# A change to a kernel

A Trainium2 kernel in raw Bass. Each change is traced through the code before it is run; then its result is given, and at the end why.

## The inputs

From the reference program:

~~~python
D_MODEL = 1024
BATCH = 1
SEQ = 1024
DEPTH = 2
DEC_BATCH = 1
DEC_SEQ = 256
PAST_LEN = 128
N_MIXERS = 2
N_ATTN_LAYERS = (DEPTH + 1) // 2
N_SSM_LAYERS = DEPTH // 2
GROUP_PATTERNS = ((128, 1), (512, 4), (2048, 16))
N_ATT_GROUPS = len(GROUP_PATTERNS)
HEADS_PER_GROUP = 16
HEAD_DIM = 64
ATT_WIDTH = HEADS_PER_GROUP * HEAD_DIM
ATT_IN_COLS = N_ATT_GROUPS * 3 * ATT_WIDTH + ATT_WIDTH
ROPE_THETA = 10000.0
SSM_WIDTH = D_MODEL
SSM_GROUP = 16
SSM_GROUPS = SSM_WIDTH // SSM_GROUP
SSM_STATE = 64
SSM_CHUNK = 128
DT_MIN = 0.001
DT_MAX = 0.1
NORM_EPS = 1e-6
kernel_name = "hybrid_dilated_attn_s5_encoder"
~~~

The reference program's inputs, by name, type and shape:

~~~text
x_prompt: float32 [1, 1024, 1024]
x_sample: float32 [1, 256, 1024]
attn_norm: float32 [1, 1024]
attn_w_in: float32 [1, 1024, 10240]
attn_w_out: float32 [1, 1024, 1024]
ssm_norm: float32 [1, 1024]
ssm_w_in: float32 [1, 1024, 2048]
ssm_a_re: float32 [1, 2, 64, 64]
ssm_a_im: float32 [1, 2, 64, 64]
ssm_log_step: float32 [1, 2, 64]
ssm_b_re: float32 [1, 2, 64, 64, 16]
ssm_b_im: float32 [1, 2, 64, 64, 16]
ssm_c_re: float32 [1, 2, 64, 16, 64]
ssm_c_im: float32 [1, 2, 64, 16, 64]
ssm_d: float32 [1, 1024]
ssm_w_glu: float32 [1, 1024, 1024]
ssm_b_glu: float32 [1, 1024]
ssm_w_out: float32 [1, 1024, 1024]
final_norm: float32 [1024]
~~~

## The kernel

This version passes the check below. Parts that the changes do not touch are left out, as marked.

~~~python
import math
from contextlib import ExitStack, contextmanager
import concourse.bass as bass
from concourse import mybir
F32 = mybir.dt.float32
F32R = mybir.dt.float32r
ALU = mybir.AluOpType
ACT = mybir.ActivationFunctionType
AX = mybir.AxisListType
P = 128
D = 1024
KT = D // P
PROMPT, SAMPLE = 1024, 256
TOK = PROMPT + SAMPLE
TILES = TOK // P
PT = PROMPT // P
GROUPS = 3
HEADS = 16
HD = 64
PAIRS = HEADS // 2
UNITS = GROUPS * PAIRS
DILATION = (1, 4, 16)
# ... lines 23 to 27 left out
SG, SC, SS = 64, 16, 64
L = 8
NC = TOK // L
PC, SCH = PROMPT // L, SAMPLE // L
GB = 8
NB = SG // GB
SCOLS = NC + 3
SAMPLE_AT = PC + 2
TWO_PI = 6.283185307179586
POWER_TASKS = 2 * NB
POWER_END = [L * 2 * (t + 1) + L * 6 * (t + 1) + max(t + 1 - NB, 0) for t in range(POWER_TASKS)]
# ... lines 39 to 74 left out
class Mem:
# ... lines 76 to 78 left out
    def sb(self, name, shape, dt=F32):
        return self.ctx.enter_context(self.nc.sbuf_tensor(f"{self.stage}_{name}", shape, dt))
    def ps(self, name, shape):
        return self.ctx.enter_context(self.nc.psum_tensor(f"{self.stage}_{name}", shape, F32))
    def sem(self, name):
        self.sems.append(self.nc.alloc_semaphore(f"{self.stage}_{name}"))
        return self.sems[-1]
# ... lines 86 to 89 left out
        for sem in Mem.zeroed:
# ... lines 91 to 114 left out
def norm_stage(nc, x, gain, ident_d, hT):
    hi, lo = hT
    with ExitStack() as ctx:
# ... lines 118 to 121 left out
        g = m.sb("gain", [P, D])
        ident = m.sb("ident", [P, P])
# ... lines 124 to 128 left out
        const_in = m.sem("const_in")
        x_in = [m.sem(f"x_in{b}") for b in range(2)]
# ... lines 131 to 199 left out
        self.eng, self.sem, self.n = eng, sem, 0
# ... lines 201 to 206 left out
def discretize(pool, do, wait_inv, tiles, bits, dec):
# ... lines 208 to 217 left out
    def reduce(x, period, parts):
        do(pool.tensor_scalar(q1, x, 1.0 / period, ROUND, ALU.mult, ALU.add))
        do(pool.tensor_scalar(k, q1, ROUND, None, ALU.subtract))
        src = x
        for part, dst in zip(parts, (q2, q3, r)[-len(parts):]):
            fused(dst, k, -part, src, ALU.mult, ALU.add)
            src = dst
# ... lines 225 to 294 left out
K_TILE, Q_TILE, V_TILE = range(3)
def chunk_slot(c):
    return (CHUNK_MMS * (c + 1) - 1) // PER_SLOT
def attend_stage(nc, w_att, w_z, shared, tables, masks_d, ident_d, hT, o_scratch, st_scratch, a, ab_d, decay_d,
                 seeds, placed_d):
    with ExitStack() as ctx:
        m = Mem(nc, ctx, "att")
        raw, wh, wl, pj = shared
        rope = m.sb("rope", [P, 2, TOK])
        mask = m.sb("mask", [P, MASK_COLS])
        ident = m.sb("ident", [P, P])
# ... lines 306 to 321 left out
        st = m.sb("stats", [P, 2, TILES, HEADS, 2])
# ... lines 323 to 325 left out
        const_in = m.sem("const_in")
        raw_in = [m.sem(f"raw_in{b}") for b in range(2)]
        w_hi, w_lo = m.sem("w_hi"), m.sem("w_lo")
# ... lines 329 to 356 left out
        def _(sp):
            def raw_load(n):
# ... lines 359 to 361 left out
                src = w_att[n // 3, n % 3] if n < 3 * UNITS else w_z[n - 3 * UNITS]
# ... lines 363 to 371 left out
            def by_class(sb, dram, g, done):
                if g == 1:
                    v = dram[0:PROMPT].rearrange("(a p r) c -> a p r c", a=2, r=4)
                    for a in range(2):
                        sp.dma_start(v[a], sb[:, a:PT:2, :]).then_inc(done, 16)
                elif g == 2:
                    v = dram[0:PROMPT].rearrange("(l i b) c -> b l i c", i=PT, b=2)
                    for b in range(2):
                        sp.dma_start(v[b], sb[64 * b:64 * b + 64, 0:PT, :]).then_inc(done, 16)
                else:
                    v = dram[0:PROMPT].rearrange("(h i p) c -> h p i c", h=2, p=P)
                    for h in range(2):
                        sp.dma_start(v[h], sb[:, 4 * h:4 * h + 4, :]).then_inc(done, 16)
# ... lines 385 to 388 left out
                for b in range(own):
                    sp.dma_start(v[b], sb[rows * b:rows * b + rows, PT:TILES, :]).then_inc(done, 16)
# ... lines 391 to 411 left out
            sp.dma_start(rope[:], tables).then_inc(const_in, 16)
            sp.dma_start(mask[:], masks_d).then_inc(const_in, 16)
            sp.dma_start(ident[:], ident_d).then_inc(const_in, 16)
# ... lines 415 to 441 left out
        def _(pool):
            def powers(task):
                kind, b = divmod(task, NB)
                base = POWER_END[task - 1] if task else 0
                ar, ai = (ab[:, j, b * GB:(b + 1) * GB].unsqueeze(2).to_broadcast([P, GB, SC]) for j in range(2))
                steps = 0
                def put(n, src):
                    nonlocal steps
                    fwd, bwd = ((L - 1 - n, n), (n - 1, L - n))[kind]
                    for rows, at in ((slice(0, 64), fwd), (slice(64, P), bwd)):
                        if base + steps:
                            pool.wait_ge(pool_step, base + steps)
                        pool.tensor_copy(place[rows, :, :, at], src[rows]).then_inc(pool_step, 1)
# ... lines 455 to 457 left out
                if kind == 0:
# ... lines 459 to 461 left out
                    pool.wait_ge(pool_step, base + 4)
# ... lines 463 to 473 left out
                for n in range(1, L + kind):
                    old = seed[:] if n == 1 else power[:, (n - 1) % 2]
                    new = power[:, n % 2]
                    if base + steps:
                        pool.wait_ge(pool_step, base + steps)
                    for j, (x, y) in enumerate(((0, ar), (1, ai), (1, ar), (0, ai))):
                        pool.tensor_tensor(prod[:, j], old[:, x], y, ALU.mult).then_inc(pool_step, 1)
                    pool.wait_ge(pool_step, base + steps + 4)
# ... lines 482 to 486 left out
                    pool.wait_ge(pool_step, base + steps)
# ... lines 488 to 494 left out
            pool.wait_ge(const_in, 48)
# ... lines 496 to 506 left out
        def _(act):
            def split_hi(n):
                act.wait_ge(raw_in[n % 2], 16 * (n // 2 + 1))
                if n >= 3:
                    act.wait_ge(chunk_done, 3 * (n - 2))
                act.copy(wh[:, n % 3], raw[:, n % 2]).then_inc(w_hi, 1)
            def exps(n):
# ... lines 514 to 517 left out
                for b, i, (_, w, _, _) in tiles:
                    for h in range(2):
                        head = 2 * (unit % PAIRS) + h
                        act.wait_ge(masked, 4 * n + 2 * b + h + 1)
                        act.activation(pr[:, b, h, 0:w], pr[:, b, h, 0:w], ACT.Exp, bias=st[:, g % 2, i, head, 0:1],
                                       scale=-1.0, accum_out=st[:, g % 2, i, head, 1:2]).then_inc(expd, 1)
            def o_evac(n):
# ... lines 525 to 529 left out
                dst, src = o_sb[:, unit % 2], po[:, 0:2 * P]
                if g == 0:
                    dst = dst[:, 2 * P * j:2 * P * (j + 1)]
                elif 2 * j >= PT:
                    dst = dst[:, PROMPT:TOK].rearrange("p (l r) -> p r l", r=DILATION[g])
                    src = src.rearrange("p (r l) -> p r l", r=DILATION[g])
                elif g == 1:
                    dst = dst[:, 0:PROMPT].rearrange("p (l r) -> p r l", r=4)[:, j]
                else:
                    dst = dst[:, 0:PROMPT].rearrange("p (l r) -> p r l", r=16)[:, 4 * j:4 * j + 4]
                    src = src.rearrange("p (r l) -> p r l", r=4)
                act.copy(dst, src).then_inc(o_out, 1)
            def chunk_evac(unit, c):
# ... lines 543 to 552 left out
                dst, src = t[:, 1 if which == Q_TILE else 0], pj[:, part]
                if which == V_TILE:
                    dst, src = to_class_order(dst, src, g, lo, n)
                else:
                    dst, src = dst[:, lo:lo + n], src[:, 0:n]
                act.copy(dst, src).then_inc(chunk_out, 1)
# ... lines 559 to 590 left out
        def _(dve):
            def split_lo(n):
                dve.wait_ge(w_hi, n + 1)
                dve.tensor_tensor(wl[:, n % 3], raw[:, n % 2], f(wh[:, n % 3]), ALU.subtract).then_inc(w_lo, 1)
# ... lines 595 to 609 left out
            def turn_evac(n):
# ... lines 611 to 614 left out
                whole = [all(k == P for _, k, _ in w[3]) for _, _, w in tiles]
# ... lines 616 to 645 left out
            dve.wait_ge(const_in, 48)
# ... lines 647 to 670 left out
        def _(pe):
# ... lines 672 to 708 left out
            def value_turn(unit):
                blocks = value_blocks(unit // PAIRS)
                pe.wait_ge(const_in, 48)
# ... lines 712 to 717 left out
            def project(unit, a, b):
                for x in range(a, min(b, 9 * CHUNK_MMS)):
# ... lines 720 to 723 left out
                    if r == 0:
                        if c % 3 == 0:
                            pe.wait_ge(w_lo, 3 * unit + which + 1)
# ... lines 727 to 751 left out
def combine_stage(nc, w_z, shared, ident_d, select_d, hT, o_scratch, st_scratch, y_scratch, placed_f, f_scratch, next_w, early):
    GH = GROUPS * HEADS
    FT = 2 * NB
    NCH = len(CHUNKS)
    with ExitStack() as ctx:
        m = Mem(nc, ctx, "comb")
        raw, wh, wl, zb = shared
        fpre = m.sb("fpre", [P, 2, 2, 4, P])
        ft = m.sb("ft", [P, 4, 2, P])
        st = m.sb("stats", [P, TILES, GROUPS, HEADS, 2])
# ... lines 762 to 766 left out
        ident = m.sb("ident", [P, P])
# ... lines 768 to 778 left out
        const_in, sel_in, sel_out = m.sem("const_in"), m.sem("sel_in"), m.sem("sel_out")
        raw_in = [m.sem(f"raw_in{b}") for b in range(2)]
# ... lines 781 to 783 left out
        w_hi, w_lo, z_done, gated, shares, exps = (
            m.sem(n) for n in ("w_hi", "w_lo", "z_done", "gated", "shares", "exps"))
        c_turned, c_hi, c_lo, cleared, spread, scaled, added, y_done = (
            m.sem(n) for n in ("c_turned", "c_hi", "c_lo", "cleared", "spread", "scaled", "added", "y_done"))
        y_stored = [m.sem(f"y_stored{c}") for c in range(NCH)]
# ... lines 789 to 794 left out
        def _(sp):
            def w_load(n):
                if n >= 4:
                    sp.wait_ge(w_lo, n - 3)
                sp.dma_start(raw[:, n % 2], w_z[n]).then_inc(raw_in[n % 2], 16)
            def o_load(n):
                if n >= 2:
                    sp.wait_ge(y_done, NCH * (n - 1))
# ... lines 803 to 809 left out
            def f_store(q):
                b, h = divmod(q, 2)
                sp.wait_ge(f_out, 2 * (q + 1))
                sp.dma_start(f_scratch[b, :, 4 * h:4 * h + 4], ft[:]).then_inc(f_stored, 16)
            def y_store(n):
                for c, (lo, cnt) in enumerate(CHUNKS):
                    sp.wait_ge(y_done, NCH * n + c + 1)
                    sp.dma_start(y_scratch[lo // P:(lo + cnt) // P, :, n].rearrange("i p t -> p i t"),
                                 y[:, lo:lo + cnt].rearrange("p (i t) -> p i t", t=P)).then_inc(y_stored[c], 16)
            for g in range(GROUPS):
                sp.dma_start(st[:, :, g].rearrange("p i h s -> p i (h s)"),
                             st_scratch[g].rearrange("(i p) c -> p i c", p=P)).then_inc(const_in, 16)
            sp.dma_start(ident[:], ident_d).then_inc(const_in, 16)
# ... lines 823 to 842 left out
            for k in range(EARLY_W):
                sp.dma_start(early[:, k], next_w[:, k]).then_inc(early_in, 16)
# ... lines 845 to 847 left out
            for c in range(NCH):
                sp.wait_ge(y_stored[c], 16 * KT)
        @block.scalar
        def _(act):
            def w_split(n):
                act.wait_ge(raw_in[n % 2], 16 * (n // 2))
                if n >= 4:
                    act.wait_ge(z_done, NCH * (n - 3))
                act.copy(wh[:, n % 3], raw[:, n % 2]).then_inc(w_hi, 1)
            def gates(n, c):
# ... lines 858 to 860 left out
                if n >= 2:
                    act.wait_ge(y_done, NCH * (n - 2) + c + 1)
# ... lines 863 to 875 left out
            act.copy(select[:], select_raw).then_inc(sel_out, 1)
            act.wait_ge(cleared, 1)
            for c, (lo, cnt) in enumerate(CHUNKS):
                act.wait_ge(c_turned, c + 1)
                act.copy(ch[:, lo:lo + cnt], bc[0:GH, c, 0:cnt]).then_inc(c_hi, 1)
# ... lines 881 to 889 left out
        def _(dve):
            dve.wait_ge(const_in, 64)
            dve.tensor_tensor(top[:], st[:, :, 0, :, 0], st[:, :, 1, :, 0], ALU.min).then_inc(shares, 1)
            dve.wait_ge(shares, 1)
            dve.tensor_tensor(total[:], top[:], st[:, :, 2, :, 0], ALU.min).then_inc(shares, 1)
# ... lines 895 to 897 left out
            for g in range(GROUPS):
                dve.tensor_tensor(share[:, :, g], top[:], st[:, :, g, :, 0], ALU.subtract).then_inc(shares, 1)
            dve.wait_ge(exps, 1)
            for g in range(GROUPS):
                dve.tensor_tensor(share[:, :, g], part[:, :, g], st[:, :, g, :, 1], ALU.mult).then_inc(shares, 1)
# ... lines 903 to 929 left out
        def _(pool):
            def w_split(n):
                pool.wait_ge(w_hi, n - 1)
                pool.tensor_tensor(wl[:, n % 3], raw[:, n % 2], f(wh[:, n % 3]), ALU.subtract).then_inc(w_lo, 1)
            pool.memset(f(both[0:P]), 0.0).then_inc(cleared, 1)
            w_split(2)
            for n in range(KT):
                if n >= 1 and n + 2 < KT:
                    w_split(n + 2)
                for c, (lo, cnt) in enumerate(CHUNKS):
                    pool.wait_ge(added, 2 * (NCH * n + c + 1))
                    pool.wait_ge(gated, NCH * n + c + 1)
                    if n >= 1:
                        pool.wait_ge(y_stored[c], 16 * n)
                    pool.tensor_tensor(y[:, lo:lo + cnt], o[:, n % 2, 0, lo:lo + cnt], gate[:, n % 2, lo:lo + cnt],
                                       ALU.mult).then_inc(y_done, 1)
        @block.tensor
        def _(pe):
# ... lines 948 to 957 left out
            def f_turn(q):
                if q == 0:
                    pe.wait_ge(const_in, 64)
# ... lines 961 to 966 left out
            def turn_shares():
                pe.wait_ge(const_in, 64)
                pe.wait_ge(shares, SHARES)
                for c, (lo, cnt) in enumerate(CHUNKS):
                    for i in range(lo // P, (lo + cnt) // P):
                        last = pe.transpose(bc[0:GH, c, i * P - lo:(i + 1) * P - lo],
                                            share[:, i].rearrange("p g h -> p (g h)"), ident[:])
                    last.then_inc(c_turned, 1)
            for n in range(1, KT):
                if n >= 2:
                    pe.wait_ge(w_lo, n - 1)
                for c, (lo, cnt) in enumerate(CHUNKS):
                    pe.wait_ge(gated, NCH * (n - 1) + c + 1)
                    cols = slice(lo, lo + cnt)
# ... lines 981 to 989 left out
                        for ready in range(c - 1, NCH if c == NCH - 1 else c):
                            spread_shares(0, ready)
                    else:
                        spread_shares(n - 1, c)
                    if turns_after(n, c) is not None:
                        f_turn(turns_after(n, c))
            for c in range(NCH):
# ... lines 997 to 1003 stand in the diff
        more = m.sb("raw", [P, EARLY_W, D])
        wh = m.sb("wh", [P, KT, D], F32R)
        wl = m.sb("wl", [P, KT, D], F32R)
        yt = m.sb("yt", [P, 2, KT, P])
        yh = m.sb("yh", [P, 2, KT, P], F32R)
        yl = m.sb("yl", [P, 2, KT, P], F32R)
        xr = m.sb("x", [P, D])
        s = m.sb("sum", [P, 2, D])
        hn = m.sb("hn", [P, D])
        assert nc.sbuf_base <= EARLY_AT
        junk = early[:, 0]
        g = m.sb("gain", [P, D])
        eps = m.sb("eps", [P, 1])
        ss, rms = (m.sb(n, [P, TILES]) for n in ("sumsq", "rms"))
        rinv = m.sb("rinv", [P, 6, TILES])
# ... lines 1019 to 1025 stand in the diff
        y_hi, y_lo, summed, added, squared, rooted, inverted, normed, turned, h_hi, h_lo = (
            m.sem(n) for n in ("y_hi", "y_lo", "summed", "added", "squared", "rooted", "inverted", "normed", "turned",
                               "h_hi", "h_lo"))
        block = ctx.enter_context(m.block())
        def raw(k):
            k = k % SLOTS_W
            return early[:, k] if k < EARLY_W else more[:, k - EARLY_W]
# ... lines 1033 to 1035 left out
        def _(sp):
            def y_load(i):
                if i >= 2:
                    sp.wait_ge(y_lo, i - 1)
                sp.dma_start(yt[:, i % 2], src[i]).then_inc(y_in[i % 2], 16)
            def x_load(i):
                sp.dma_start(xr[:], res[i * P:(i + 1) * P, :]).then_inc(x_in, 16)
            def w_load(k):
                if k >= SLOTS_W:
                    j = k - SLOTS_W
                    sp.wait_ge(w_lo[j % 2], j // 2 + 1)
                sp.dma_start(raw(k), w_d[:, k]).then_inc(raw_in[k], 16)
            y_load(0)
            for k in range(EARLY_W, SLOTS_W):
                w_load(k)
            x_load(0)
            for k in range(SLOTS_W, KT):
                w_load(k)
# ... lines 1054 to 1059 stand in the diff
                sp.wait_ge(added, i + 1)
# ... lines 1061 to 1066 stand in the diff
        def _(act):
            def tile_hi(i):
                act.wait_ge(y_in[i % 2], 16 * (i // 2 + 1))
                if i >= 2:
                    act.wait_ge(summed, i - 1)
                act.copy(yh[:, i % 2], yt[:, i % 2]).then_inc(y_hi, 1)
            def w_split(k):
                if k >= EARLY_W:
                    act.wait_ge(raw_in[k], 16)
                act.copy(wh[:, k], raw(k)).then_inc(w_hi, 1)
# ... lines 1077 to 1082 left out
            for i in range(TILES):
# ... lines 1084 to 1092 left out
                for h in range(2):
                    act.wait_ge(turned, 2 * i + h + 1)
                    act.copy(turned_tile(hh, i, h), tb[:, i % 2, h].rearrange("p (k t) -> p k t", k=4)).then_inc(h_hi, 1)
        @block.vector
        def _(dve):
# ... lines 1098 to 1100 left out
            def w_rest(k):
                dve.wait_ge(w_hi, k + 1)
                dve.tensor_tensor(wl[:, k], raw(k), f(wh[:, k]), ALU.subtract).then_inc(w_lo[0], 1)
            def h_rest(i):
                for h in range(2):
                    dve.wait_ge(h_hi, 2 * i + h + 1)
                    dve.tensor_tensor(turned_tile(hl, i, h), tb[:, i % 2, h].rearrange("p (k t) -> p k t", k=4),
                                      f(turned_tile(hh, i, h)), ALU.subtract).then_inc(h_lo, 1)
# ... lines 1109 to 1115 left out
            dve.wait_ge(const_in, 32)
            for i in range(TILES):
                dve.wait_ge(summed, i + 1)
                dve.wait_ge(x_in, 16 * (i + 1))
# ... lines 1120 to 1137 left out
        def _(pool):
            for k in range(1, KT, 2):
                pool.wait_ge(w_hi, k + 1)
                pool.tensor_tensor(wl[:, k], raw(k), f(wh[:, k]), ALU.subtract).then_inc(w_lo[1], 1)
        @block.tensor
        def _(pe):
            for i in range(TILES + 1):
                if i < TILES:
# ... lines 1146 to 1148 left out
                    for k in range(KT):
                        if i == 0:
                            pe.wait_ge(w_lo[k % 2], k // 2 + 1)
                        for h in range(2):
                            cols = slice(512 * h, 512 * h + 512)
# ... lines 1154 to 1156 left out
                if i >= 1:
                    j = i - 1
                    if j == 0:
                        pe.wait_ge(const_in, 32)
                    pe.wait_ge(normed, j + 1)
                    for h in range(2):
                        if j >= 2:
                            pe.wait_ge(h_lo, 2 * (j - 2) + h + 1)
                        for k in range(4):
                            last = pe.transpose(tb[:, j % 2, h, k * P:(k + 1) * P],
                                                hn[:, (4 * h + k) * P:(4 * h + k + 1) * P], ident[:])
                        last.then_inc(turned, 1)
TURN = 8
QG = 4
TAPS = 2 * L - 1
TAP_ROWS = P // QG
PAIR_COLS = NC // 2 + 1
def carry_over(dve, done, base, before, after, decay, tmp):
    own = decay[:, :, 0].unsqueeze(3).to_broadcast(list(before.shape))
    cross = decay[:, :, 1, ::-1].unsqueeze(3).to_broadcast(list(before.shape))
    dve.tensor_tensor(tmp[:, 0], before, own, ALU.mult).then_inc(done, 1)
    dve.tensor_tensor(tmp[:, 1][:, :, ::-1], before, cross, ALU.mult).then_inc(done, 1)
    dve.wait_ge(done, base + 1)
# ... lines 1180 to 1186 stand in the diff
    KERNEL_TILE = NB + 1
    HALVES = SG // QG
    with ExitStack() as ctx:
        m = Mem(nc, ctx, "front")
        at = base
        def placed(name, shape, dt=F32):
            nonlocal at
            tile = nc.alloc_sbuf_tensor_at(f"front_{name}", shape, dt, offset=at)
            at += 4 * math.prod(shape[1:])
            return tile
        en = placed("entering", [P, 2, 4, 2, NC])
        yb = placed("y", [P, 2, GB, NC])
        e_more = [placed(f"e{b}", [P, 2, GB, L * SC])[:] for b in range(1, SETS)]
# ... lines 1200 to 1206 stand in the diff
        ub = m.sb("ub", [P, GB * NC])
        fm = m.sb("f", [P, 2, QG * 2 * P])
        dec = m.sb("decay", [P, 2, SG, 2, 2])
        pair_tmp = m.sb("pair_tmp", [P, 2, QG, 2, PAIR_COLS])
        t1, t2 = (pair_tmp[:, j].rearrange("p g r n -> p (g r n)")[:, 0:4 * SG]
                  .rearrange("p (g r n) -> p g r n", r=2, n=2) for j in range(2))
        u = ub[:].rearrange("p (g n) -> p g n", g=GB)
        fh = fm[:].rearrange("p b (g r n) -> p b g r n", g=QG, r=2)
        ek = fm[:].rearrange("p b (r g n) -> p b r g n", r=2, g=QG)
        kk = ub[:, 0:TAPS * SC]
        more = m.sb("more", [P, 5 * QG * SC])
        small = (ub[:, QG * TAPS * SC:(QG * TAPS + 5 * QG) * SC], more[:])
        bk = [v[:, 0:2 * QG * SC].rearrange("p (r g c) -> p r g c", r=2, g=QG) for v in small]
        ck = [v[:, 2 * QG * SC:4 * QG * SC].rearrange("p (r g c) -> p r g c", r=2, g=QG) for v in small]
        sk = [v[:, 4 * QG * SC:4 * QG * SC + SC] for v in small]
        late_u, late_m = (u, *u_more), (raw[:], *m_more)
# ... lines 1223 to 1225 left out
        raw_in, f_in = m.sem("raw_in"), [m.sem(f"f_in{b}") for b in range(2)]
        w_hi, w_lo, done, out, stored = (m.sem(n) for n in ("w_hi", "w_lo", "done", "out", "stored"))
# ... lines 1228 to 1231 left out
        late_in = [m.sem(f"late_in{b}") for b in range(SETS)]
        y_stored = [m.sem(f"y_stored{b}") for b in range(2)]
        en_fwd, en_bwd, y_done, y_out, whole = (m.sem(n) for n in ("en_fwd", "en_bwd", "y_done", "y_out", "whole"))
        block = ctx.enter_context(m.block())
        def kernels_after(n, c):
            q = len(CHUNKS) * (n - KERNEL_TILE) + c
            return q if 0 <= q < HALVES else None
# ... lines 1239 to 1246 stand in the diff
                    sp.wait_ge(k_done, q - 1)
                    sp.wait_ge(k_skip, q - 1)
                b, h = divmod(q, 2)
                g = slice(QG * q, QG * q + QG)
                sp.dma_start(ek[:, q % 2], e_scratch[b, :, :, QG * h:QG * h + QG]).then_inc(k_in[q % 2], 16)
                sp.dma_start(bk[q % 2], bb_scratch[:, :, g]).then_inc(k_in[q % 2], 16)
                sp.dma_start(ck[q % 2], c0_scratch[:, :, g]).then_inc(k_in[q % 2], 16)
                sp.dma_start(sk[q % 2], skip_d[:, q]).then_inc(k_in[q % 2], 16)
            def store_u(n):
                for j in range(GB):
                    sp.dma_start(u_scratch[n, :, :, j].rearrange("s c n -> c s n"),
                                 ot[j * SC:(j + 1) * SC].rearrange("p (s n) -> p s n", s=L)).then_inc(stored, 16)
                for h in range(2):
                    if n >= 1:
                        sp.wait_ge(left, GB * (n - 1) + QG * (h + 1))
                    sp.dma_start(fh[:, h], f_scratch[n, :, QG * h:QG * h + QG]).then_inc(f_in[h], 16)
                sp.wait_ge(stored, 16 * GB * (n + 1))
                sp.dma_start(u, u_scratch[n].rearrange("s c g n -> (s c) g n")).then_inc(u_in, 16)
            def late_load(b):
                landed = late_in[b % SETS]
                sp.dma_start(late_u[b % SETS], u_scratch[b].rearrange("s c g n -> (s c) g n")).then_inc(landed, 16)
                sp.dma_start(late_e[b % SETS], e_scratch[b]).then_inc(landed, 16)
                for s in range(L):
# ... lines 1270 to 1276 stand in the diff
                    w_load(n + 1)
                else:
                    sp.wait_ge(w_lo, NT)
                    sp.wait_ge(k_done, HALVES)
                    sp.wait_ge(k_stored, 16 * HALVES)
                    late_load(0)
                for c in range(len(CHUNKS)):
                    if c == len(CHUNKS) - 1:
                        sp.wait_ge(out, 3 * (n + 1))
                        if n < NB:
# ... lines 1287 to 1290 left out
                    if q is not None:
# ... lines 1292 to 1294 left out
                        if q + 2 < HALVES:
                            kernel_load(q + 2)
                if n == NB:
                    sp.wait_ge(left, SG)
                    kernel_load(0)
                    kernel_load(1)
            sp.wait_ge(done, 3 * NT)
            for b in range(1, SETS):
                late_load(b)
            for b in range(NB):
                if b + SETS < NB:
# ... lines 1306 to 1312 stand in the diff
            for b in range(2):
                sp.wait_ge(y_stored[b], 16 * L * NB // 2)
        def part(g, rows):
            return ps[rows, g % 4, 0:2 * NC].rearrange("p (r n) -> p r n", r=2)
# ... lines 1317 to 1323 stand in the diff
            w_split(0)
            for n in range(NT):
                if n + 1 < NT:
                    w_split(n + 1)
                for c, (lo, cnt) in enumerate(CHUNKS):
                    act.wait_ge(done, 3 * n + c + 1)
                    if n >= 1 and c == 0:
                        act.wait_ge(stored, 16 * (GB * min(n, NB) + max(n - NB, 0)))
                    src = pj[:, c, 0:cnt]
                    if n < NB:
                        dst = ot[:].rearrange("p (s n) -> p n s", s=L)[:, lo // L:(lo + cnt) // L]
                        act.copy(dst, src.rearrange("p (n s) -> p n s", s=L)).then_inc(out, 1)
                    else:
                        act.activation(ot[:, lo:lo + cnt], src, ACT.Silu).then_inc(out, 1)
                    q = kernels_after(n, c)
                    if q is not None:
                        act.wait_ge(k_done, q + 1)
                        if q >= 1:
                            act.wait_ge(k_stored, 16 * q)
                        act.copy(kk[:, (L - 1) * SC:], ps[:, 0, 0:L * SC]).then_inc(k_out, 1)
                        act.copy(kk[:, 0:(L - 1) * SC], ps[:, 1, 0:(L - 1) * SC]).then_inc(k_out, 1)
                if 1 <= n <= NB:
                    for g in range(GB * (n - 1), GB * n):
                        act.wait_ge(left, g + 1)
# ... lines 1348 to 1359 stand in the diff
                pool.wait_ge(w_hi, n + 1)
                pool.tensor_tensor(wl[:, n % 2], raw[:], f(wh[:, n % 2]), ALU.subtract).then_inc(w_lo, 1)
            w_split(0)
            pool.memset(st[:, :, :, 0:1], 0.0).then_inc(zeroed, 1)
            pool.memset(st[:, :, :, PC + 1:SAMPLE_AT + 1], 0.0).then_inc(zeroed, 1)
            for n in range(NT):
                if n + 1 < NT:
                    w_split(n + 1)
                for c in range(len(CHUNKS)):
                    q = kernels_after(n, c)
                    if q is not None:
                        pool.wait_ge(k_out, 2 * (q + 1))
                        tap0 = kk[:, (L - 1) * SC:L * SC]
                        pool.tensor_tensor(tap0, tap0, sk[q % 2], ALU.add).then_inc(k_skip, 1)
            pool.wait_ge(done, 3 * NT)
            for q in range(SG // 4):
                if q >= 2:
                    pool.wait_ge(y_done, 4 * (q - 1))
                pool.wait_ge(whole, 4 * (q + 1))
                g = slice(4 * q, 4 * q + 4)
                pool.tensor_copy(en[0:64, q % 2, :, :, 0:PC], st[0:64, g, :, 0:PC]).then_inc(en_fwd, 1)
                pool.tensor_copy(en[0:64, q % 2, :, :, PC:NC], st[0:64, g, :, SAMPLE_AT:SCOLS - 1]).then_inc(en_fwd, 1)
        @block.vector
        def _(dve):
            dve.wait_ge(dec_in, 16)
            dve.wait_ge(zeroed, 2)
            for q in range(HALVES):
                for g in range(QG * q, QG * q + QG):
                    dve.wait_ge(left, g + 1)
                    src = part(g, slice(64, 128))
                    dve.tensor_copy(st[64:128, g, :, 1:1 + PC], src[:, :, 0:PC][:, :, ::-1]).then_inc(bwd, 1)
                    dve.tensor_copy(st[64:128, g, :, SAMPLE_AT + 1:SCOLS], src[:, :, PC:NC][:, :, ::-1]).then_inc(bwd, 1)
# ... lines 1392 to 1395 left out
                gs = slice(QG * q, QG * q + QG)
                carry_over(dve, paired, 4 * q, st[:, gs, :, 1:SCOLS - 1:2], st[:, gs, :, 2:SCOLS:2], dec[:, 0, gs],
                           pair_tmp)
            dve.wait_ge(paired, 4 * HALVES)
            def scan_step(c, n):
                prev = st[:, :, :, bass.ds(2 * c, n, step=SAMPLE_AT)]
                cur = st[:, :, :, bass.ds(2 * c + 2, n, step=SAMPLE_AT)]
                own = dec[:, 1, :, 0].unsqueeze(3).to_broadcast([P, SG, 2, n])
                cross = dec[:, 1, :, 1, ::-1].unsqueeze(3).to_broadcast([P, SG, 2, n])
# ... lines 1405 to 1416 left out
            with dve.Fori(SCH // 2 // TURN, PC // 2 // TURN) as q:
                for j in range(TURN):
                    scan_step(TURN * q + j, 1)
            def complete(h):
                gs = slice(QG * h, QG * h + QG)
                if h >= 1:
                    dve.wait_ge(whole, 4 * h)
# ... lines 1424 to 1441 stand in the diff
                pe.wait_ge(u_in, 16 * (b + 1))
                for j in range(GB):
                    g = GB * b + j
                    if j % QG == 0:
                        pe.wait_ge(f_in[j // QG], 16 * (b + 1))
                    if g >= 4:
                        pe.wait_ge(fwd, 2 * (g - 3))
                        pe.wait_ge(bwd, 2 * (g - 3))
                    for ri in range(2):
                        last = pe.matmul(ps[:, g % 4, ri * NC:(ri + 1) * NC], fh[:, j // QG, j % QG, ri], u[:, j],
                                         start=True, stop=True)
                    last.then_inc(left, 1)
            def kernels(q):
                pe.wait_ge(k_in[q % 2], 64 * (q // 2 + 1))
                if q == 0:
                    pe.wait_ge(fwd, 2 * SG)
                    pe.wait_ge(bwd, 2 * SG)
                else:
                    pe.wait_ge(k_out, 2 * q)
                for ri in range(2):
                    for j in range(QG):
                        pe.matmul(ps[TAP_ROWS * j:TAP_ROWS * j + SC, 0, 0:SC], bk[q % 2][:, ri, j], ck[q % 2][:, ri, j],
                                  start=(ri == 0), stop=(ri == 1))
                for ri in range(2):
                    for j in range(QG):
                        rows = slice(TAP_ROWS * j, TAP_ROWS * j + SC)
                        pe.matmul(ps[rows, 0, SC:L * SC], bk[q % 2][0:64, ri, j], ek[0:64, q % 2, ri, j, 0:(L - 1) * SC],
# ... lines 1469 to 1472 left out
            for n in range(NT):
                pe.wait_ge(w_lo, n + 1)
                for c, (lo, cnt) in enumerate(CHUNKS):
# ... lines 1476 to 1481 left out
                    last.then_inc(done, 1)
# ... lines 1483 to 1486 left out
            for g in range(SG):
                b, j = divmod(g, GB)
                if j == 0:
                    pe.wait_ge(late_in[b % SETS], 16 * (L + 2) * (b // SETS + 1))
                if g == 0:
                    pe.wait_ge(k_out, 2 * HALVES)
                if g >= 4:
                    pe.wait_ge(y_out, g - 3)
                o = ps[:, g % 4, 0:NC]
                pe.matmul(o, late_m[b % SETS][:, j], late_u[b % SETS][:, j], start=True, stop=False)
                if g % 4 == 0:
                    pe.wait_ge(en_fwd, 2 * (g // 4 + 1))
                    pe.wait_ge(en_bwd, 2 * (g // 4 + 1))
# ... lines 1500 to 1502 left out
                last.then_inc(y_done, 1)
def close_stage(nc, w_d, bias_d, y_scratch, z_scratch, mid, w2_d, res, gain, dest, d_stored):
    EARLY = 2
    ALL = 3 * KT
    with ExitStack() as ctx:
        m = Mem(nc, ctx, "close")
        base = at = -(-nc.sbuf_base // 32) * 32
# ... lines 1510 to 1526 left out
        raw = m.sb("raw", [P, 2, KT, P])
# ... lines 1528 to 1544 left out
        const_in, gain_in = m.sem("const_in"), m.sem("gain_in")
        raw_in, z_in, y_in, x_in = ([m.sem(f"{n}{b}") for b in range(2)] for n in ("raw_in", "z_in", "y_in", "x_in"))
        v_in = [m.sem(f"v_in{b}") for b in range(len(v))]
        next_in, next_hi, next_lo = m.sem("next_in"), m.sem("next_hi"), m.sem("next_lo")
        hi, lo_, w_hi, w_lo, done, sig, mul, stored = (
            m.sem(n) for n in ("hi", "lo", "w_hi", "w_lo", "done", "sig", "mul", "stored"))
# ... lines 1551 to 1562 left out
        def _(sp):
            def w_load(n):
                if n >= 2:
                    sp.wait_ge(w_lo, n - 1)
                sp.dma_start(raw[:, n % 2], w_d[n]).then_inc(raw_in[n % 2], 16)
            def v_load(b):
                if b >= len(v):
                    sp.wait_ge(lo_, blocks_split(b - len(v)))
                sp.dma_start(v[b % len(v)], y_scratch[b]).then_inc(v_in[b % len(v)], 16)
# ... lines 1572 to 1581 left out
            def x_load(i):
                sp.dma_start(xr[:, i % 2], res[i * P:(i + 1) * P, :]).then_inc(x_in[i % 2], 16)
            def next_load(n):
                if n >= 1:
                    sp.wait_ge(next_lo, n)
                sp.dma_start(nraw[:], w2_d[:, n]).then_inc(next_in, 16)
# ... lines 1588 to 1592 left out
            sp.dma_start(bias[:], bias_d).then_inc(const_in, 16)
# ... lines 1594 to 1610 left out
            sp.wait_ge(done, ALL)
            sp.dma_start(yt[1][:, 0:KT - 1], mid[1, :, 0:KT - 1]).then_inc(y_in[1], 16)
            x_load(0)
            sp.dma_start(g[:], gain).then_inc(gain_in, 16)
# ... lines 1615 to 1628 left out
        def _(act):
            def w_split(n):
                act.wait_ge(raw_in[n % 2], 16 * (n // 2 + 1))
                if n >= 2:
                    act.wait_ge(done, 3 * (n - 1))
                act.copy(wh[:, n % 2], raw[:, n % 2]).then_inc(w_hi, 1)
            def gates(n, c):
                lo, cnt = CHUNKS[c]
                act.wait_ge(done, 3 * n + c + 1)
# ... lines 1638 to 1641 left out
            def next_split(n):
                act.wait_ge(next_in, 16 * (n + 1))
                act.copy(oh[:, n], nraw[:]).then_inc(next_hi, 1)
            def late_hi(i):
                act.wait_ge(mul, GATED + 1)
                act.copy(yh[i][:, KT - 1], sg[:, i * P:(i + 1) * P]).then_inc(y_hi, 1)
                act.wait_ge(y_in[i], 16)
                act.copy(yh[i][:, 0:KT - 1], yt[i][:, 0:KT - 1]).then_inc(y_hi, 1)
            def tile_hi(i):
                act.wait_ge(y_in[i % 2], 16 * (i // 2 + 1))
                act.wait_ge(summed, i - 1)
                act.copy(yh[i % 2][:], yt[i % 2][:]).then_inc(y_hi, 1)
            for b in range(NB):
# ... lines 1655 to 1657 left out
                for lo, cnt in block_parts(b):
                    act.copy(gh[:, b, lo:lo + cnt].rearrange("p (n t) -> p t n", t=L),
                             v[b % len(v)][:, :, lo // L:(lo + cnt) // L]).then_inc(hi, 1)
            act.wait_ge(const_in, 16)
# ... lines 1662 to 1672 left out
            act.wait_ge(done, ALL)
# ... lines 1674 to 1685 left out
        def _(dve):
            def w_rest(n):
                dve.wait_ge(w_hi, n + 1)
                dve.tensor_tensor(wl[:, n % 2], raw[:, n % 2], f(wh[:, n % 2]), ALU.subtract).then_inc(w_lo, 1)
# ... lines 1690 to 1731 left out
            for i in range(TILES):
                dve.wait_ge(summed, i + 1)
                dve.wait_ge(x_in[i % 2], 16 * (i // 2 + 1))
# ... lines 1735 to 1754 left out
        def _(pe):
            def product(n, c, k):
# ... lines 1757 to 1760 left out
                if k == KT - 1:
                    last.then_inc(done, 1)
            for k in range(KT):
                if k >= 1:
                    pe.wait_ge(lo_, blocks_split(k))
                for n in range(2):
                    if k == 0:
                        pe.wait_ge(w_lo, n + 1)
# ... lines 1769 to 1772 left out
            for n in range(2, KT):
                pe.wait_ge(w_lo, n + 1)
# ... lines 1775 to 1792 left out
def build(nc, a, y_out):
    Mem.zeroed = []
    out_stored = [nc.alloc_semaphore(f"out_stored{b}") for b in range(2)]
    with ExitStack() as ctx:
# ... lines 1797 to 1800 left out
        y_scratch = dram("y_scratch", [TILES, P, KT, P])
        x1_scratch = dram("x1_scratch", [TOK, D])
        ab_scratch = dram("ab_scratch", [P, 4, SG])
        bb_scratch = dram("bb_scratch", [P, 2, SG, SC])
        c0_scratch = dram("c0_scratch", [P, 2, SG, SC])
        decay_scratch = dram("decay_scratch", [P, 2, SG, 2, 2])
        placed_f = dram("placed_f", [NB, P, 2, GB, L * SC])
        f_scratch = dram("f_scratch", [NB, P, GB, 2, P])
        e_scratch = dram("e_scratch", [NB, P, 2, GB, L * SC])
        kernel_scratch = dram("kernel_scratch", [SG, TAP_ROWS, TAPS * SC])
        u_scratch = dram("u_scratch", [NB, L, SC, GB, NC])
        ys_scratch = dram("ys_scratch", [NB, P, L, NC])
        z_scratch = dram("z_scratch", [KT, P, TOK])
        y2_scratch = dram("y2_scratch", [TILES, P, KT, P])
        early = nc.alloc_sbuf_tensor_at("w_early", [P, EARLY_W, D], F32, offset=EARLY_AT)
        with ExitStack() as held:
            hT = tuple(held.enter_context(nc.sbuf_tensor(n, [P, KT, TOK], F32R)) for n in ("hT_hi", "hT_lo"))
            norm_stage(nc, a["x"], a["attn_norm"], a["ident"], hT)
            shared = (held.enter_context(nc.sbuf_tensor("w_raw", [P, 2, KT, P], F32)),
                      held.enter_context(nc.sbuf_tensor("w_hi", [P, 3, KT, P], F32R)),
                      held.enter_context(nc.sbuf_tensor("w_lo", [P, 3, KT, P], F32R)),
                      held.enter_context(nc.psum_tensor("pj", [P, 3, 512], F32)))
            attend_stage(nc, a["w_att"], a["w_z"], shared, a["rope"], a["masks"], a["ident"], hT, o_scratch, st_scratch, a,
                         ab_scratch, decay_scratch, (bb_scratch, c0_scratch), (placed_f, e_scratch))
            combine_stage(nc, a["w_z"], shared, a["ident"], a["select"], hT, o_scratch, st_scratch, y_scratch, placed_f, f_scratch,
                          a["w_out"], early)
        with ExitStack() as held:
            base = -(-nc.sbuf_base // 32) * 32
# ... lines 1829 to 1837 stand in the diff
def lay_out(np, x):
    def tiles(w, n):
        return np.ascontiguousarray(w.reshape(KT, P, -1, n).transpose(2, 1, 0, 3))
    def per_state(v):
        return np.ascontiguousarray(v.reshape((P,) + v.shape[2:]))
    skip = np.zeros((QG, TAP_ROWS, SG // QG, SC), np.float32)
    for c in range(SC):
        skip[:, c, :, c] = x["ssm_d"].reshape(SG // QG, QG, SC)[:, :, c].T
    skip = skip.reshape(P, SG // QG, SC)
# ... lines 1847 to 1864 left out
        "w_out": tiles(x["attn_w_out"][0], D)[0],
        "ssm_norm": np.ascontiguousarray(np.broadcast_to(x["ssm_norm"], (P, D))),
        "w_ssm": tiles(x["ssm_w_in"][0], P),
# ... lines 1868 to 1893 left out
~~~

## The check

Each version is built for the chip and then run in the instruction-level simulator with its race detector on. The run must end, and the outputs must be finite and agree with the reference within bounds. A version can fail by a data race, a semaphore race, a deadlock, NaN or inf, wrong values, a read of memory that it has not written, or a refusal by the build. The simulator fills memory that was never written with NaN and refuses most reads of bytes that still belong to an earlier tile.

## Change 1, to the kernel above

~~~diff
--- before.py
+++ after.py
@@ -997,7 +997,7 @@
                 spread_shares(KT - 1, c)
 EARLY_W = 2
 EARLY_AT = 221152
-def mix_stage(nc, src, w_d, early, res, gain, res_out, hh, hl, ident_d):
+def mix_stage(nc, src, w_d, early, res, gain, res_out, hh, hl, ident_d, next_w, next_raw):
     SLOTS_W = 2 * EARLY_W
     with ExitStack() as ctx:
         m = Mem(nc, ctx, "mix")
@@ -1019,7 +1019,7 @@
         ident = m.sb("ident", [P, P])
         ob = m.ps("out", [P, 2, 2, 512])
         tb = m.ps("turn", [P, 2, 2, 512])
-        const_in, x_in = m.sem("const_in"), m.sem("x_in")
+        const_in, x_in, next_in = m.sem("const_in"), m.sem("x_in"), m.sem("next_in")
         raw_in = [m.sem(f"raw_in{k}") for k in range(KT)]
         w_hi, w_lo = m.sem("w_hi"), [m.sem(f"w_lo{b}") for b in range(2)]
         y_in, s_stored = ([m.sem(f"{n}{b}") for b in range(2)] for n in ("y_in", "s_stored"))
@@ -1054,6 +1054,7 @@
             y_load(1)
             sp.dma_start(g[:], gain).then_inc(const_in, 16)
             sp.dma_start(ident[:], ident_d).then_inc(const_in, 16)
+            sp.dma_start(next_raw[:], next_w[0]).then_inc(next_in, 16)
             for i in range(TILES):
                 if i + 2 < TILES:
                     y_load(i + 2)
@@ -1061,6 +1062,7 @@
                 if i + 1 < TILES:
                     x_load(i + 1)
                 sp.dma_start(res_out[i * P:(i + 1) * P, :], s[:, i % 2]).then_inc(s_stored[i % 2], 16)
+            sp.wait_ge(next_in, 16)
             for b in range(2):
                 sp.wait_ge(s_stored[b], 16 * TILES // 2)
         @block.scalar
@@ -1180,7 +1182,7 @@
     dve.tensor_tensor(after, after, tmp[:, 0], ALU.add).then_inc(done, 1)
     dve.wait_ge(done, base + 3)
     dve.tensor_tensor(after, after, tmp[:, 1], ALU.add).then_inc(done, 1)
-def ssm_stage(nc, w_d, base, hh, hl, skip_d, f_scratch, e_scratch, bb_scratch, c0_scratch, decay_scratch,
+def ssm_stage(nc, w_d, raw, base, hh, hl, skip_d, f_scratch, e_scratch, bb_scratch, c0_scratch, decay_scratch,
               u_scratch, z_scratch, kernel_scratch, y_scratch, st):
     NT = 2 * KT
     SETS = 4
@@ -1200,7 +1202,6 @@
         u_more = [placed(f"u_late{b}", [P, GB, NC])[:] for b in range(1, SETS)]
         m_more = [placed(f"m{b}", [P, GB, P])[:] for b in range(1, SETS)]
         assert at <= base + 8 * KT * TOK
-        raw = m.sb("raw", [P, KT, P])
         wh = m.sb("wh", [P, 2, KT, P], F32R)
         wl = m.sb("wl", [P, 2, KT, P], F32R)
         ot = m.sb("ot", [P, TOK])
@@ -1239,8 +1240,7 @@
         @block.sync
         def _(sp):
             def w_load(n):
-                if n >= 1:
-                    sp.wait_ge(w_lo, n)
+                sp.wait_ge(w_lo, n)
                 sp.dma_start(raw[:], w_d[n]).then_inc(raw_in, 16)
             def kernel_load(q):
                 if q >= 2:
@@ -1270,7 +1270,6 @@
                     sp.dma_start(late_m[b % SETS][s * SC:(s + 1) * SC],
                                  kernel_scratch[b * GB:(b + 1) * GB, 0:SC, (L - 1 - s) * SC:(2 * L - 1 - s) * SC]
                                  .rearrange("g c n -> c g n")).then_inc(landed, 16)
-            w_load(0)
             sp.dma_start(dec[:], decay_scratch).then_inc(dec_in, 16)
             for n in range(NT):
                 if n + 1 < NT:
@@ -1306,7 +1305,7 @@
                     sp.wait_ge(y_done, GB * (b + 1))
                     late_load(b + SETS)
                 sp.wait_ge(y_out, GB * (b + 1))
-                for t in range(L):
+                for t in range(L if b < NB - 1 else L // 2):
                     sp.dma_start(y_scratch[b, :, t].rearrange("(g c) n -> c g n", c=SC),
                                  yb[t * SC:(t + 1) * SC, b % 2]).then_inc(y_stored[b % 2], 16)
             sp.wait_ge(stored, 16 * (GB * NB + NT - NB))
@@ -1317,7 +1316,8 @@
         @block.scalar
         def _(act):
             def w_split(n):
-                act.wait_ge(raw_in, 16 * (n + 1))
+                if n >= 1:
+                    act.wait_ge(raw_in, 16 * n)
                 if n >= 2:
                     act.wait_ge(done, 3 * (n - 1))
                 act.copy(wh[:, n % 2], raw[:]).then_inc(w_hi, 1)
@@ -1348,12 +1348,29 @@
                         src = part(g, slice(0, 64))
                         act.copy(st[0:64, g, :, 1:1 + PC], src[:, :, 0:PC]).then_inc(fwd, 1)
                         act.copy(st[0:64, g, :, SAMPLE_AT + 1:SCOLS], src[:, :, PC:NC]).then_inc(fwd, 1)
+            def enter(q):
+                act.wait_ge(whole, 4 * (q + 1))
+                if q >= 2:
+                    act.wait_ge(y_done, 4 * (q - 1))
+                g = slice(4 * q, 4 * q + 4)
+                act.copy(en[64:128, q % 2, :, :, 0:PC], st[64:128, g, :, 0:PC][:, :, :, ::-1]).then_inc(en_bwd, 1)
+                act.copy(en[64:128, q % 2, :, :, PC:NC], st[64:128, g, :, SAMPLE_AT:SCOLS - 1][:, :, :, ::-1])\
+                   .then_inc(en_bwd, 1)
+            act.wait_ge(done, 3 * NT)
+            enter(0)
+            enter(1)
             for g in range(SG):
                 b = g // GB
+                if g >= 4 and g % 4 == 0 and g // 4 + 1 < HALVES:
+                    enter(g // 4 + 1)
                 act.wait_ge(y_done, g + 1)
                 if g % GB == 0 and b >= 2:
                     act.wait_ge(y_stored[b % 2], 16 * L * (b // 2))
                 act.activation(yb[:, b % 2, g % GB], ps[:, g % 4, 0:NC], ACT.Gelu_apprx_tanh).then_inc(y_out, 1)
+            act.wait_ge(y_out, SG)
+            for t in range(L // 2, L):
+                act.dma_start(y_scratch[NB - 1, :, t].rearrange("(g c) n -> c g n", c=SC),
+                              yb[t * SC:(t + 1) * SC, (NB - 1) % 2]).then_inc(y_stored[(NB - 1) % 2], 16)
         @block.gpsimd
         def _(pool):
             def w_split(n):
@@ -1424,18 +1441,8 @@
                 carry_over(dve, whole, 4 * h, st[:, gs, :, 0:SCOLS - 2:2], st[:, gs, :, 1:SCOLS - 1:2], dec[:, 0, gs],
                            pair_tmp)
             dve.wait_ge(step, 4 * (PC // 2) + 1)
-            complete(0)
-            dve.wait_ge(done, 3 * NT)
-            for q in range(HALVES):
-                if q + 1 < HALVES:
-                    complete(q + 1)
-                dve.wait_ge(whole, 4 * (q + 1))
-                if q >= 2:
-                    dve.wait_ge(y_done, 4 * (q - 1))
-                g = slice(4 * q, 4 * q + 4)
-                dve.tensor_copy(en[64:128, q % 2, :, :, 0:PC], st[64:128, g, :, 0:PC][:, :, :, ::-1]).then_inc(en_bwd, 1)
-                dve.tensor_copy(en[64:128, q % 2, :, :, PC:NC], st[64:128, g, :, SAMPLE_AT:SCOLS - 1][:, :, :, ::-1])\
-                   .then_inc(en_bwd, 1)
+            for h in range(HALVES):
+                complete(h)
         @block.tensor
         def _(pe):
             def leaving(b):
@@ -1829,9 +1836,11 @@
             held.enter_context(nc.sbuf_tensor("hidden", [P, 2 * KT * TOK], F32))
             hh, hl = (nc.alloc_sbuf_tensor_at(n, [P, KT, TOK], F32R, offset=base + 4 * KT * TOK * j)
                       for j, n in enumerate(("hidden_hi", "hidden_lo")))
-            mix_stage(nc, y_scratch, a["w_out"], early, a["x"], a["ssm_norm"], x1_scratch, hh, hl, a["ident"])
+            next_raw = held.enter_context(nc.sbuf_tensor("next_raw", [P, KT, P], F32))
+            mix_stage(nc, y_scratch, a["w_out"], early, a["x"], a["ssm_norm"], x1_scratch, hh, hl, a["ident"],
+                      a["w_ssm"], next_raw)
             st = held.enter_context(nc.sbuf_tensor("states", [P, SG, 2, SCOLS], F32))
-            ssm_stage(nc, a["w_ssm"], base, hh, hl, a["skip"], f_scratch, e_scratch, bb_scratch, c0_scratch,
+            ssm_stage(nc, a["w_ssm"], next_raw, base, hh, hl, a["skip"], f_scratch, e_scratch, bb_scratch, c0_scratch,
                       decay_scratch, u_scratch, z_scratch, kernel_scratch, ys_scratch, st)
         close_stage(nc, a["w_glu"], a["b_glu"], ys_scratch, z_scratch, y2_scratch, a["w_out2"], x1_scratch,
                     a["final_norm"], y_out, out_stored)
~~~

### Trace

1. Hunks in order.
 - `mix_stage` gains `next_w`, `next_raw`, a semaphore `next_in`, one DMA on sync and one wait on sync.
 - `ssm_stage` takes `raw` as an argument; `raw = m.sb("raw", [P, KT, P])` goes.
 - `w_load(0)` goes; `w_load(n)` always waits on `w_lo`.
 - Sync stores `t` in 0..3 only for b = 7.
 - Scalar `w_split` waits for `raw_in` 16*n.
 - Scalar gains `enter(q)`, which fills `en[64:128]` and raises `en_bwd`, and four DMAs on `y_stored[1]`.
 - Vector loses the `en` copies and the `done`, `y_done` waits; it runs `complete(0..15)`.
 - `build` allocates `next_raw` between `hidden` and the mix tensors.

2. First weight tile. `sp.dma_start(next_raw[:], next_w[0])` moves [P, KT, P] from `a["w_ssm"]`, the shape that `w_d[0]` had. `sp.wait_ge(next_in, 16)` stands before the mix block ends. By the Trainium skill's DMA page the full 16 means that all bytes have landed. `next_raw` is held across both stages. Does scalar read it early in ssm? `w_split(0)` has no wait, but the load was waited for in the previous block. The tile is ready.

3. `raw_in` counts. Loads are now n = 1..15. n = 1 waits `w_lo` >= 1 and brings 16; `w_split(1)` waits 16. n = 8 waits 128, n = 15 waits 240. `w_lo` >= n means that pool has read `raw` for n-1, and `w_lo` itself follows `w_hi`, so scalar has read it too. `late_m[0]` is `raw[:]`, reloaded after `w_lo` >= 16. No loop remains open.

4. `enter(q)` and its sources. `whole` is raised only by vector, four per `complete`. `enter(0)` waits 4, `enter(1)` 8, `enter(15)` 64. All four increments of one group must have occurred, and `complete(h)` touches only `gs`, so the groups read are finished. Partitions 64..127 of `en` are disjoint from pool's 0..63. A reversed SBUF source with a `copy` on ScalarE is an element step along the partition.

5. Is `en` written while `hh` is still being read? `en` lies over the hidden region. `act.wait_ge(done, 3 * NT)` = 48 stands before `enter(0)`, so the projections are finished. Vector no longer writes there. `complete` uses `st`, `dec` and `pair_tmp`, none of them placed over `hh`, so dropping its `done` wait exposes nothing.

6. Can scalar and PE block each other? PE at g = 0 needs `en_bwd` 2, at g = 4 needs 4, both supplied ahead of the loop. At scalar g = 4, `enter(2)` waits `y_done` >= 4, met by PE groups 0..3. At g = 8, `enter(3)` waits `y_done` >= 8; PE g = 7 needs `y_out` >= 4, already given. At g = 56, `enter(15)` waits 56, and PE g = 55 needs `y_out` >= 52. At g = 60 the guard is 16 < 16, false. Slots `q % 2` are reused only after `y_done` 4*(q-1). The cycle does not form.

7. Split final stores. For b = 7 both queues add to `y_stored[1]`. The scalar wait at g = 56 is 16*8*3 = 384, from b = 1, 3, 5. Can a b = 7 increment fill it? Sync starts b = 7 only after `y_out` 64, and scalar starts its part after `y_out` 64 as well, both later than that wait. Final value 512 = 16*8*4 is waited by sync. DMAs on scalar are HWDGE. Closed.

8. Space in ssm. Bytes per partition: hidden 81920, `next_raw` 4096, states 64*2*163*4 = 83456, `wh` and `wl` 16384, `ot` 5120, `ub` 5120, `fm` 8192, `dec` 2048, `pair_tmp` 5184, `more` 1280. Sum 212800. The SBUF page gives about 208 KiB usable, 212992, after the 16 KiB descriptor scratch. The sum is what it was before, 192 bytes below.

9. Space in mix. `early` is fixed at 221152 and ends at 229344, just under 224 KiB = 229376. So the 16 KiB scratch, if reserved, cannot be at the top; it must lie at the bottom, and the stack starts at 16384 or a little later. Sum up to the assert: hidden 81920, `next_raw` 4096, `more` 8192, `wh` and `wl` 65536, `yt`, `yh`, `yl` 24576, `xr` 4096, `s` 8192, `hn` 4096: 200704. With 16384 that is 217088, and `assert nc.sbuf_base <= EARLY_AT` passes.

10. What comes after the assert? `g` 4096 ends at 221184, 32 bytes above `EARLY_AT`. `eps`, `ss`, `rms`, `rinv` and `ident` add 4 + 40 + 40 + 240 + 512 = 836, ending near 222020, with any padding more. Before the change the same end was near 217924. The assert stands too early to notice. A fixed-address tensor over a stack tensor is accepted elsewhere (`hh` over `hidden`), so the build would not object on that ground.

11. What does the overlap meet? `early[:, 0]` is `raw(0)`, `raw(4)` and `junk`. `w_split(0)` on scalar reads `raw(0)` with no DMA wait, while sync issues `sp.dma_start(g[:], gain)` and the `ident` load. `w_load(4)` is `sp.dma_start(raw(k), w_d[:, k])` into the same bytes, followed by the `g` and `ident` loads with no wait on `raw_in[4]`. The DMA page says that two DMAs on one queue are not ordered in their writes. That is write against write on `ident`'s bytes, with nothing between. `junk` would also overwrite `ident`, whose transposes run each tile.

12. The finding rests on where the stack starts. The base is not printed. With a start at 0 the mix end is 205636, free of `early`. For 16384 speak the top placement of `early` and the ssm total sitting 192 bytes under 208 KiB, with heavy reuse of `ub` and `pair_tmp`.

13. Weighing: the synchronisation in ssm closes everywhere, its riskiest access being `enter` over `en`, ordered by `done` and `y_done`. The likely fault is the 4 KiB growth pushing `g`, `eps` and `ident` into `early[:, 0]`. It would be met first as unordered accesses in mix, before wrong values. The forecast is a data race, with doubt over the base.

Verdict before the run: it fails with a data race (chance of passing: 40 in 100).

### Result

The version failed with a data race.

~~~text
RaceCondition: Single-core race (core 0)
WRITE(mix_eps) without proper synchronization with prior op READ(w_early_49) which is Activation instruction #1086, but this WRITE is only synchronized with Activation instructions through #1085.
Prior Instruction I-17193 : ACT TensorCopy out=[dt.float32r@mix_wh_set:[[8192, 128], [1, 1024]]] in=[dt.float32@w_early_49_set:[[2048, 128], [1, 1024]]]  update:S[mix_w_hi]++1
Current Instruction I-17326 : DVE Memset out=[dt.float32@mix_eps_set:[[1, 128], [1, 1]]] mode=Const constant=897988541  update:S[mix_inverted]++1
~~~

## Trying a fix

Steps 10 and 11 found it. The `next_raw` tile moves the stack up 4096 bytes, so `mix_eps` lies in `w_early_49`, whose slot 0 Activation #1086 reads in `w_split(0)`; the DVE Memset is ordered only through #1085. Putting `g` in `early[:, 1]` gives the 4096 bytes back.

~~~diff
--- before.py
+++ after.py
@@ -1011,11 +1011,11 @@
         s = m.sb("sum", [P, 2, D])
         hn = m.sb("hn", [P, D])
-        assert nc.sbuf_base <= EARLY_AT
         junk = early[:, 0]
-        g = m.sb("gain", [P, D])
+        g = early[:, 1]
         eps = m.sb("eps", [P, 1])
         ss, rms = (m.sb(n, [P, TILES]) for n in ("sumsq", "rms"))
         rinv = m.sb("rinv", [P, 6, TILES])
         ident = m.sb("ident", [P, P])
+        assert nc.sbuf_base <= EARLY_AT
         ob = m.ps("out", [P, 2, 2, 512])
         tb = m.ps("turn", [P, 2, 2, 512])
@@ -1053,4 +1053,5 @@
                 w_load(k)
             y_load(1)
+            sp.wait_ge(w_lo[1], 3)
             sp.dma_start(g[:], gain).then_inc(const_in, 16)
             sp.dma_start(ident[:], ident_d).then_inc(const_in, 16)
~~~

The small tiles return to their addresses before the change, ending near 218000, and the moved assert now covers them. Slot 1 holds `raw(1)` and `raw(5)`; `w_lo[1]` at 3 follows both readers of k = 5 and its landed load. The wait needs only loads already issued, so no cycle should form. Left are the left-out uses of `g` and a fault in the ssm hunks that the race hid. Chance of passing: 77 in 100.

The patched version passed the check.

The pass confirms that the overlap was the fault and that every left-out use of `g` accepts the new view; it was not run on a chip. The patch cures the fault and keeps the prefetch, but the gain, `ident` and `next_raw` loads now stand behind `w_lo[1]` at 3. "Slot 0" and "`w_split(0)`" are likely readings: the message gives no k, k = 4 reads that slot too, and the calls are left out.

## Why change 1 failed

The message states the rule: a write by one engine needs synchronisation with another engine's earlier read of the same bytes. DVE and ACT run in parallel, and nothing printed orders the setup memset of `eps` after a weight copy on ACT. In the passing kernel, placement alone protected these lines: the stack ended below `early`.

A run on a chip could give wrong values: if the base is as assumed, `raw(4)` and the small tensors share bytes, so weights or constants can be overwritten, depending on the order in which the writes and reads fall.

The trace in hindsight. The forecast was right. Steps 9 and 10 decided it. The base of 16384 was a guess, as step 12 says; the failing run settles only that `eps` overlaps.

Step 11 is false in `raw(0)` being read "while sync issues" the `g` and `ident` loads. Both loads stand after `w_load(4)`, which waits for `w_lo[0]` >= 1, likely raised first by `w_rest(0)`, and that only after `w_hi` 1. Step 11 also missed the reported writer, the `eps` memset. Its second pair, the `w_load(4)` and `ident` writes, was not reported; the patched version lacks the overlap. The patched version keeps `enter` and the split stores and passed, which supports steps 4 to 7.

To carry over. When a tensor is held across a stage that also uses a fixed-address buffer, add up every later stack allocation against that address, including those made after the assert.
